# A change to a kernel

A Trainium2 kernel in raw Bass. Each change is traced through the code before it is run; then its result is given, and at the end why.

## The inputs

From the reference program:

~~~python
D_MODEL = 1024
BATCH = 1
SEQ = 2048
DEPTH = 1
CHUNK = 64
D_MIX = D_MODEL
DN_HEADS = 4
DN_HEAD_DIM = 128
DN_WIDTH = DN_HEADS * DN_HEAD_DIM
SHORT_CONV = 4
CONF_WIDTH = D_MIX - DN_WIDTH
CONF_KERNEL = 31
C_IN = 4 * DN_WIDTH + 2 * DN_HEADS + 2 * CONF_WIDTH
N_GROUPS = 4
EXPERTS_PER_GROUP = 8
N_EXPERTS = N_GROUPS * EXPERTS_PER_GROUP
TOP_K = 2
D_EXPERT = 512
MOE_BLOCK = 128
EPS = 1e-6
kernel_name = 'hybrid_deltanet_conformer_hiermoe'
_drawn_inputs = setup_inputs
def setup_inputs(seed: int = 0) -> dict:
    key = jax.random.key(seed)
    ks = jax.random.split(key, 21)
    f32 = jnp.float32
    def nrm(k, shape, scale):
        return jax.random.normal(k, shape, f32) * scale
    def gain(k, shape):
        return 1.0 + 0.01 * jax.random.normal(k, shape, f32)
    x = nrm(ks[0], (BATCH, SEQ, D_MODEL), 1.0)
    norm_mix = gain(ks[1], (DEPTH, D_MODEL))
    w_in = nrm(ks[2], (DEPTH, D_MODEL, C_IN), D_MODEL ** -0.5)
    conv_qkv = nrm(ks[3], (DEPTH, SHORT_CONV, 3 * DN_WIDTH), SHORT_CONV ** -0.5)
    a_log = jnp.log(jax.random.uniform(ks[4], (DEPTH, DN_HEADS), f32, 1.0, 16.0))
    dt = jnp.exp(jax.random.uniform(ks[5], (DEPTH, DN_HEADS), f32, math.log(1e-3), math.log(1e-1)))
    dt_bias = dt + jnp.log(-jnp.expm1(-dt))
    o_norm = gain(ks[6], (DEPTH, DN_HEAD_DIM))
    w_dw = nrm(ks[7], (DEPTH, CONF_KERNEL, CONF_WIDTH), CONF_KERNEL ** -0.5)
    b_dw = nrm(ks[8], (DEPTH, CONF_WIDTH), 0.01)
    ln_g = gain(ks[9], (DEPTH, CONF_WIDTH))
    ln_b = nrm(ks[10], (DEPTH, CONF_WIDTH), 0.01)
    w_out = nrm(ks[11], (DEPTH, D_MIX, D_MODEL), D_MIX ** -0.5)
    norm_ffn = gain(ks[12], (DEPTH, D_MODEL))
    w_rg = nrm(ks[13], (DEPTH, D_MODEL, N_GROUPS), D_MODEL ** -0.5)
    b_rg = nrm(ks[14], (DEPTH, N_GROUPS), 0.01)
    w_re = nrm(ks[15], (DEPTH, D_MODEL, N_EXPERTS), D_MODEL ** -0.5)
    b_re = nrm(ks[16], (DEPTH, N_EXPERTS), 0.01)
    w_gate = nrm(ks[17], (DEPTH, N_EXPERTS, D_MODEL, D_EXPERT), D_MODEL ** -0.5)
    w_up = nrm(ks[18], (DEPTH, N_EXPERTS, D_MODEL, D_EXPERT), D_MODEL ** -0.5)
    w_down = nrm(ks[19], (DEPTH, N_EXPERTS, D_EXPERT, D_MODEL), D_EXPERT ** -0.5)
    norm_final = gain(ks[20], (D_MODEL,))
    return {'x': x, 'norm_mix': norm_mix, 'w_in': w_in, 'conv_qkv': conv_qkv, 'a_log': a_log,
            'dt_bias': dt_bias, 'o_norm': o_norm, 'w_dw': w_dw, 'b_dw': b_dw, 'ln_g': ln_g,
            'ln_b': ln_b, 'w_out': w_out, 'norm_ffn': norm_ffn, 'w_rg': w_rg, 'b_rg': b_rg,
            'w_re': w_re, 'b_re': b_re, 'w_gate': w_gate, 'w_up': w_up, 'w_down': w_down,
            'norm_final': norm_final}
def setup_inputs(seed=0):
    import zlib
    import numpy as np
    out = dict(_drawn_inputs(seed))
    spreads = {}
    factors = {'norm_mix': 2.817,
     'o_norm': 4.316,
     'b_dw': 3.367,
     'ln_g': 4.798,
     'ln_b': 5.158,
     'norm_ffn': 3.16,
     'b_rg': 3.976,
     'b_re': 3.71,
     'norm_final': 5.895}
    for name, (base, spread) in spreads.items():
        noise = np.random.default_rng([zlib.crc32(name.encode()), seed]).standard_normal(out[name].shape)
        drawn = base * np.exp(spread * noise) if base else spread * noise
        out[name] = __import__('jax').numpy.asarray(drawn.astype(out[name].dtype))
    for name, factor in factors.items():
        out[name] = (out[name] * factor).astype(out[name].dtype)
    return out
~~~

## The kernel

This version passes the check below. Parts that the changes do not touch are left out, as marked.

~~~python
from contextlib import ExitStack
import concourse.bass as bass
from concourse import mybir
F32 = mybir.dt.float32
I32 = mybir.dt.int32
U32 = mybir.dt.uint32
ACT = mybir.ActivationFunctionType
ALU = mybir.AluOpType
AX = mybir.AxisListType
P = 128
D = 1024
SEQ = 2048
KD = D // P
H = 4
DN = H * P
CF = D - DN
DN_COLS = 4 * DN + 2 * H
SHORT = 4
G_TOK = 256
NG = SEQ // G_TOK
NT = SEQ // P
LEVELS = 7
EPS = 1e-6
EXP_LN = "natural_log_exp_and_others"
# ... lines 25 to 27 left out
N_GROUPS = 4
EXP_PER_GROUP = 8
N_EXP = N_GROUPS * EXP_PER_GROUP
N_LOGIT = N_GROUPS + N_EXP
C_ID, C_TRI, C_STRICT, C_ONES, C_LVL = 0, 1, 2, 3, 4
N_CONST = 4 + LEVELS
class Signal:
    def __init__(self, sem, per=1, lead=1):
        self.sem, self.per, self.lead = sem, per, lead
    def after(self, eng, rnd, k=None):
        k = self.per if k is None else k
        eng.wait_ge(self.sem, rnd * self.per + k + self.lead)
def bcast(ap, n):
    return ap.unsqueeze(len(ap.shape)).to_broadcast([*ap.shape, n])
def mid(ap, n):
    return ap.unsqueeze(1).to_broadcast([ap.shape[0], n, ap.shape[1]])
def deltanet_pass(nc, ctx, env):
    x, w_in, y_dnT = env["x"], env["w_in"], env["y_dnT"]
    consts, banks = env["consts"], env["banks"]
    own = ctx.enter_context(ExitStack())
    def sb(name, shape, dt=F32):
        return own.enter_context(nc.sbuf_tensor(name, shape, dt))
# ... lines 50 to 63 stand in the diff
    xr = sb("x_rstd", [P, 2])
    hT = sb("hT", [P, KD, G_TOK])
    U = sb("u_raw", [P, 12, G_TOK + SHORT - 1])
    QKV = [sb(f"qkv{i}", [P, 12, G_TOK]) for i in range(2)]
    ZS = [sb(f"silu_z{i}", [P, 2, DN]) for i in range(2)]
# ... lines 69 to 112 left out
    sem = env["sem"]
    PIECES = [(4 * DN, DN_COLS)] + [(n * DN, (n + 1) * DN) for n in range(4)]
    weights_in = [sem(f"p1_weights_in{n}") for n in range(len(PIECES))]
    params_in = sem("p1_params_in")
    x_in = Signal(sem("p1_x_in"), 16)
    y_out = Signal(sem("p1_y_out"), 16)
    once = sem("p1_once")
    bank_full = sem("p1_bank_full")
    bank_taken = sem("p1_bank_taken")
    x_sq = Signal(sem("p1_x_squared"), 2)
    x_ln = Signal(sem("p1_x_ln"))
    x_rs = Signal(sem("p1_x_rstd"))
    x_nrm = Signal(sem("p1_x_normed"), 2)
# ... lines 126 to 131 left out
    z_exp = Signal(sem("p1_z_exp"))
    z_silu = Signal(sem("p1_z_silu"), 3)
# ... lines 134 to 182 left out
    def units(g):
# ... lines 184 to 192 left out
        if g < NG - 1:
            order += ["z0", "z1"]
        return {name: n for n, name in enumerate(order)}
    U_ITER = len(units(1))
    U_FIRST = len(units(-1)) + len(units(0))
    ONCE = 1 + 2 + LEVELS - 2
# ... lines 199 to 205 stand in the diff
                self.bp = (like * U_ITER + U_FIRST - U_ITER) % 2
            else:
                self.base = self.bp = 0 if like < 0 else len(units(-1))
        def bank(self, name):
# ... lines 210 to 215 left out
        def full(self, eng, name):
            eng.wait_ge(bank_full, self.base + self.u[name] + 1 + 1)
        def taken(self, eng, name):
            eng.wait_ge(bank_taken, self.base + self.u[name] + 1 + 1)
    last = Iter(NG - 1, NG - 1)
    last.base, last.bp, last.u = last.base + len(last.u), (last.bp + len(last.u)) % 2, {"y1": 0}
# ... lines 222 to 229 left out
    def tok(g, j=0, n=G_TOK):
        return bass.ds(g * G_TOK + j * P, n)
    def sp(eng):
        eng.dma_start(nm_bc[:, :], env["norm_mix"].partition_broadcast(P)).then_inc(params_in, 16)
        eng.dma_start(convw[:, :, :], env["conv_qkvT"]).then_inc(params_in, 16)
        eng.dma_start(onorm[:, :], env["o_norm"].rearrange("(p a) -> p a", a=1)).then_inc(params_in, 16)
# ... lines 236 to 242 stand in the diff
        def body(it):
# ... lines 244 to 249 stand in the diff
        def store_y(g):
            eng.dma_start(y_dnT[:, tok(g)].rearrange("(h p) t -> p h t", p=P), yT[:, :, :]).then_inc(y_out.sem, 16)
        over_groups(eng, body)
        last.taken(eng, "y1")
        store_y(NG - 1)
    def pe(eng):
        def transposes(it):
            for n in range(4):
                j, half = n // 2, n % 2
                it.open_bank(eng, f"h{n}")
                if half == 0:
                    x_nrm.after(eng, it.g + 1, j + 1)
                for q in range(4):
                    k = half * 4 + q
                    ins = eng.transpose(it.bank(f"h{n}")[:, q * P:(q + 1) * P], xt[:, j, k * P:(k + 1) * P], ident)
                ins.then_inc(bank_full, 1)
        def quarters(it):
# ... lines 267 to 271 left out
            dst = it.bank("ba")
# ... lines 273 to 276 left out
            ins.then_inc(bank_full, 1)
            yield
            for b in range(6):
# ... lines 280 to 282 left out
                dst = it.bank(f"c{b}")
                for q in range(4):
# ... lines 285 to 289 left out
                    if q == 3:
                        ins.then_inc(bank_full, 1)
                    yield
            for j in range(2):
# ... lines 294 to 296 left out
                dst = it.bank(f"z{j}")
                for q in range(4):
# ... lines 299 to 301 left out
                    if q == 3:
                        ins.then_inc(bank_full, 1)
                    yield
        def y_transpose(it, g, j):
# ... lines 306 to 309 left out
            ins.then_inc(bank_full, 1)
# ... lines 311 to 401 left out
        def body(it):
            quarter = quarters(it) if it.fill else iter(())
            fill = lambda: next(quarter, None)
# ... lines 405 to 416 left out
    def act(eng):
        def norm(group):
            eng.wait_ge(x_in.sem, group * 16 + 16 + 1)
# ... lines 420 to 428 left out
        def take_h(it):
            for n in range(4):
                j, half = n // 2, n % 2
# ... lines 432 to 434 left out
        def take(it, name):
            if not it.fill:
                return
            it.full(eng, name)
            src, nxt = it.bank(name), 1 - it.p
            if name == "ba":
                eng.activation(ba[:, :, :], src[:, 0:16].rearrange("p (j c) -> p j c", j=2), ACT.Copy).then_inc(bank_taken, 1)
            elif name[0] == "c":
                b = int(name[1])
                if b == 0:
                    hist.after(eng, it.g)
                eng.activation(U[:, 2 * b:2 * b + 2, SHORT - 1:], src[:, :].rearrange("p (c t) -> p c t", c=2),
                               ACT.Copy).then_inc(bank_taken, 1)
            else:
                j = int(name[1])
                if it.chain and j == 0:
                    y_rows.after(eng, it.g * 2 - 1)
                eng.activation(ZS[nxt][:, j, :], src[:, :], ACT.Copy).then_inc(bank_taken, 1)
# ... lines 453 to 468 left out
        def tile(it, j):
# ... lines 470 to 484 left out
            if j == 0:
# ... lines 486 to 490 left out
                eng.activation(ez[:, :, :], ZS[it.p][:, :, :], ACT.Exp, scale=-1.0).then_inc(z_exp.sem, 1)
# ... lines 492 to 514 left out
            eng.activation(osq[:, :, :], o[:, :, :], ACT.Square).then_inc(o_sq.sem, 1)
# ... lines 516 to 548 left out
        eng.wait_ge(params_in, 16 * 5)
# ... lines 550 to 552 left out
    def dve(eng):
        def normed(group, tiles=(0, 1)):
            x_rs.after(eng, group)
            for j in tiles:
                eng.scalar_tensor_tensor(out=xt[:, j, :], in0=xt[:, j, :], scalar=xr[:, j:j + 1], in1=nm_bc[:, :],
                                         op0=ALU.mult, op1=ALU.mult).then_inc(x_nrm.sem, 1)
        def convolve(it, b, half):
            if not it.fill:
                return
            n = it.g + 1
            dst = QKV[1 - it.p]
            if half == 0:
                it.taken(eng, f"c{b}")
                if b == 0 and it.chain:
                    ks_full.after(eng, it.g * 2 - 1)
            for tap in (2 * half, 2 * half + 1):
                for c in (2 * b, 2 * b + 1):
                    src = U[:, c, tap:tap + G_TOK]
                    w = convw[:, tap, c:c + 1]
                    if tap == 0:
                        eng.tensor_scalar(dst[:, c, :], src, w, None, ALU.mult).then_inc(conv.sem, 1)
                    else:
                        conv.after(eng, n, b * 8 + 2 * (tap - 1) + c % 2 + 1)
                        eng.scalar_tensor_tensor(out=dst[:, c, :], in0=src, scalar=w, in1=dst[:, c, :],
                                                 op0=ALU.mult, op1=ALU.add).then_inc(conv.sem, 1)
            if b == 5 and half == 1:
                eng.tensor_copy(U[:, :, 0:SHORT - 1], U[:, :, G_TOK:]).then_inc(hist.sem, 1)
        def gates_in(it):
            n = it.g + 1
            it.taken(eng, "ba")
            eng.tensor_tensor(ga[:, 0], ba[:, :, H:2 * H], mid(dtb[:, :], 2), ALU.add).then_inc(gate_a.sem, 1)
# ... lines 584 to 586 left out
        def gates_out(it):
# ... lines 588 to 590 left out
            eng.tensor_scalar(ge[:, 0], ge[:, 0], 1.0, None, ALU.add).then_inc(gate_g.sem, 1)
            eng.tensor_tensor(ga[:, 2], ga[:, 2], ge[:, 2], ALU.add).then_inc(gate_g.sem, 1)
            gate_g.after(eng, n, 2)
            eng.reciprocal(beta[p][:, :, :], ge[:, 0]).then_inc(gate_g.sem, 1)
            eng.tensor_tensor(gt[p][:, :, :], ga[:, 2], mid(nega[:, :], 2), ALU.mult).then_inc(gate_g.sem, 1)
        def tile(it, j):
# ... lines 597 to 628 left out
            eng.tensor_tensor(T_[:, :, :], mid(ident, H), Aoff[0][:, :, :], ALU.subtract).then_inc(inv.sem, 1)
            a0T_full.after(eng, T)
            eng.tensor_tensor(M[:, :, :], mid(ident, H), B0, ALU.subtract).then_inc(inv.sem, 1)
            if j == 1:
                convolve(it, 3, 0)
            for l in range(1, LEVELS):
# ... lines 635 to 651 left out
                if j == 0 and l >= 2:
                    convolve(it, (l - 2) // 2, l % 2)
                if j == 1 and l == 1:
                    convolve(it, 3, 1)
                    if it.fill:
                        gates_in(it)
                if j == 1 and 2 <= l <= 5:
# ... lines 659 to 666 stand in the diff
            eng.tensor_tensor(vd[:, :, :], vh[:, :, :], bcast(dec, P), ALU.mult).then_inc(vd_in.sem, 1)
            if j == 0:
                convolve(it, 2, 1)
            o2_full.after(eng, T)
            o_q.after(eng, T)
            eng.tensor_tensor(o[:, :, :], o[:, :, :], B0, ALU.add).then_inc(o_sum.sem, 1)
            ds_full.after(eng, T)
            st_dec.after(eng, T)
            eng.tensor_tensor(S[:, :, :], S[:, :, :], B1, ALU.add).then_inc(state.sem, 1)
# ... lines 676 to 678 left out
            eng.tensor_reduce(oss[:, :], osq[:, :, :], AX.X, ALU.add).then_inc(o_red.sem, 1)
            o_rs.after(eng, T)
            if j == 0:
                eng.wait_ge(bank_full, it.base + 1)
            elif it.y_before:
                it.full(eng, "y1")
            eng.tensor_tensor(Y[j][:, :, :], o[:, :, :], bcast(ors[:, :], P), ALU.mult).then_inc(y_rows.sem, 1)
            y_rows.after(eng, T, 1)
# ... lines 687 to 699 stand in the diff
            eng.tensor_tensor(S[:, :, :], S[:, :, :], bcast(egl, P), ALU.mult).then_inc(st_dec.sem, 1)
        def body(it):
            if it.chain:
# ... lines 703 to 716 left out
        eng.wait_ge(params_in, 16 * 5)
# ... lines 718 to 722 left out
    def pool(eng):
        def tile(it, j):
            T = it.g * 2 + j
            d_exp.after(eng, T)
            eng.tensor_tensor(Du[:, :, :], Du[:, :, :], mid(tri, H), ALU.mult).then_inc(du_mask.sem, 1)
            a_mat.after(eng, T)
            vhat_full.after(eng, T - 1)
            for l in range(LEVELS):
                eng.tensor_tensor(Aoff[l][:, :, :], A[:, :, :], mid(const(C_LVL + l), H), ALU.mult).then_inc(a_lvl.sem, 1)
# ... lines 732 to 736 left out
    def started(name, program):
        def run(eng):
            for s in ahead[name]:
                eng.sem_inc(s.sem if isinstance(s, Signal) else s, 1)
# ... lines 741 to 744 left out
def conformer_pass(nc, ctx, env):
    x, w_in, w_out = env["x"], env["w_in"], env["w_out"]
    consts, banks, eps = env["consts"], env["banks"], env["eps"]
    own = ctx.enter_context(ExitStack())
    def sb(name, shape, dt=F32):
# ... lines 750 to 768 stand in the diff
    hT = sb("hT2", [P, KD, G_TOK])
    sg = sb("glu_sigmoid", [P, CB, G_TOK])
    G = [sb(f"glu{i}", [P, CB, HIST + G_TOK]) for i in range(2)]
    C = [sb(f"conv_out{i}", [P, CB, G_TOK]) for i in range(2)]
# ... lines 773 to 776 left out
    res = sb("residual", [P, 2, D])
    x2 = [sb(f"x_mixed{i}", [P, 2, D]) for i in range(2)]
    x2ss = sb("x_mixed_sumsq", [P, 2])
    x2rs = sb("x_mixed_rstd", [P, 2])
    h2 = sb("h_ffn", [P, 2, D])
    h2T = sb("h_ffnT", [P, KD, G_TOK])
    logits = env["logits"]
    v4 = lambda b: b[:, :].rearrange("p (h n) -> p h n", h=4)
# ... lines 785 to 804 stand in the diff
    hist = Signal(sem("p2_history"))
    ahead = dict(
        sync=[x_in, ydn_in, res_in, x2_out, h2_out],
        tensor=[h_full, glu_full, mean_full, var_full, out_full, h2_full, log_full],
        scalar=[x_sq, x_ln, x_rs, h_taken, h2_taken, c_sq, v_ln, v_rs, silu_c, sigm, x2_sq, x2_ln, x2_rs],
        vector=[x_nrm, h2_nrm, centred, c_nrm, glu, conv, x2_sum, logit, hist],
# ... lines 811 to 813 left out
        def __init__(self, s, parity, steady=False):
# ... lines 815 to 819 left out
    def over_steps(eng, body):
# ... lines 821 to 825 left out
        for s in range(NG - 2, NG + 2):
            body(Step(s, s % 2))
    def tok(g, j=0, n=G_TOK):
        return bass.ds(g * G_TOK + j * P, n)
    def by_tile(dram, g):
        return dram[tok(g), :].rearrange("(j p) d -> p j d", p=P)
# ... lines 832 to 848 stand in the diff
                h_full.after(eng, s + 1)
                load_x(s + 2)
            if it.out:
                if it.steady or s >= 2:
                    x2_sum.after(eng, s - 2)
                eng.dma_start(ydn[:, :, :], env["y_dnT"][:, tok(s - 1)].rearrange("(h p) t -> p h t", p=P)).then_inc(ydn_in.sem, 16)
                eng.dma_start(res[:, :, :], by_tile(x, s - 1)).then_inc(res_in.sem, 16)
            if it.logits:
                h2_nrm.after(eng, s - 2)
                eng.dma_start(by_tile(env["h_rows"], s - 2), h2[:, :, :]).then_inc(h2_out.sem, 16)
            if it.out:
# ... lines 860 to 869 stand in the diff
        def transposes(g, src, full, waits, ready):
            for n in range(4):
# ... lines 872 to 887 stand in the diff
                    ins = eng.matmul(ring[b][:, part * G_TOK:(part + 1) * G_TOK], w_cf[:, k, c * P:(c + 1) * P],
                                     hT[:, k, :], start=(k == 0), stop=(k == KD - 1))
# ... lines 890 to 903 stand in the diff
                    centred.after(eng, s - 2)
                for b in range(CB):
                    ins = eng.matmul(mean_v, mean_w[:, :], C[1 - it.p][:, b, :], start=(b == 0), stop=(b == CB - 1))
                ins.then_inc(mean_full.sem, 1)
# ... lines 908 to 922 stand in the diff
                    v_ln.after(eng, s - 2)
                for b in range(CB):
                    ins = eng.matmul(var_v, mean_w[:, :], csq[:, b, :], start=(b == 0), stop=(b == CB - 1))
                ins.then_inc(var_full.sem, 1)
            if it.proj:
                for b in range(1, 4):
                    glu_unit(it, b)
            def out_tile(j):
                for half in range(2):
                    if j == 1:
                        x2_sum.after(eng, s - 1, half + 1)
                    elif it.steady or s >= 2:
                        x2_sum.after(eng, s - 2, 3 + half)
                    for k in range(KD):
                        y = ydn if k < CB else ycf
                        ins = eng.matmul(outb[half][:, :], y[:, k % CB, j * P:(j + 1) * P],
                                         w_o[:, k, half * HALF:(half + 1) * HALF], start=(k == 0), stop=(k == KD - 1))
                    ins.then_inc(out_full.sem, 1)
# ... lines 941 to 956 stand in the diff
        def x_norm(g):
            x_in.after(eng, g)
            for j in range(2):
                x_sq.after(eng, g, j)
                eng.activation(junk[:, :], xt[:, j, :], ACT.Square, accum_out=xss[:, j:j + 1]).then_inc(x_sq.sem, 1)
            x_sq.after(eng, g)
            eng.activation(xr[:, :], xss[:, :], ACT.Ln, bias=eps[:, 0:1], scale=1.0 / D).then_inc(x_ln.sem, 1)
            x_ln.after(eng, g)
            eng.activation(xr[:, :], xr[:, :], ACT.Exp, scale=-0.5).then_inc(x_rs.sem, 1)
        def take(g, full, dst, sig):
            for n in range(4):
# ... lines 968 to 992 stand in the diff
                eng.activation(vrs[:, :], var_v, ACT.Ln, bias=eps[:, 0:1]).then_inc(v_ln.sem, 1)
                v_ln.after(eng, s - 1)
                eng.activation(vrs[:, :], vrs[:, :], ACT.Exp, scale=-0.5).then_inc(v_rs.sem, 1)
                eng.preload_act_table_set(SILU)
                c_nrm.after(eng, s - 1)
                if it.steady or s >= 2:
# ... lines 999 to 1002 left out
            if it.proj:
                eng.preload_act_table_set(SIGMOID)
                for b in range(CB):
                    glu_full.after(eng, s + 1, b + 1)
# ... lines 1007 to 1024 stand in the diff
        def normed(g):
            x_rs.after(eng, g)
            for j in range(2):
                eng.scalar_tensor_tensor(out=xt[:, j, :], in0=xt[:, j, :], scalar=xr[:, j:j + 1], in1=nm_bc[:, :],
                                         op0=ALU.mult, op1=ALU.mult).then_inc(x_nrm.sem, 1)
        def glu_unit(it, b):
            if not it.proj:
                return
            g = it.s + 1
            sigm.after(eng, g, b + 1)
            if b == 0 and (it.steady or it.s >= 0):
                if it.steady or it.s >= 1:
                    conv.after(eng, it.s - 1)
                hist.after(eng, it.s)
            eng.tensor_tensor(G[1 - it.p][:, b, HIST:], ring[b][:, 0:G_TOK], sg[:, b, :], ALU.mult).then_inc(glu.sem, 1)
        def convolve(it, t0, n):
            if not it.conv:
                return
            src, dst = G[it.p], C[it.p]
            if t0 == 0:
                glu.after(eng, it.s)
                if it.steady or it.s >= 1:
                    hist.after(eng, it.s - 1)
                if it.steady or it.s >= 2:
                    silu_c.after(eng, it.s - 2)
            for tap in range(t0, t0 + n):
                for b in range(CB):
                    w = taps[:, tap, b:b + 1]
                    if tap == 0:
                        ins = eng.tensor_scalar(dst[:, b, :], src[:, b, tap:tap + G_TOK], w, cols[:, 0, b:b + 1],
                                                ALU.mult, ALU.add)
                    else:
                        conv.after(eng, it.s, CB * (tap - 1) + b + 1)
# ... lines 1058 to 1075 stand in the diff
                x2_rs.after(eng, s - 2)
                if it.steady or s >= 3:
                    h2_out.after(eng, s - 3)
                    h2_full.after(eng, s - 3)
                for j in range(2):
                    eng.scalar_tensor_tensor(out=h2[:, j, :], in0=x2[it.p][:, j, :], scalar=x2rs[:, j:j + 1],
                                             in1=nf_bc[:, :], op0=ALU.mult, op1=ALU.mult).then_inc(h2_nrm.sem, 1)
            if it.out:
                mean_full.after(eng, s - 1)
                c = C[1 - it.p]
                eng.tensor_tensor(c[:, :, :], c[:, :, :], mid(mean_v, CB), ALU.subtract).then_inc(centred.sem, 1)
            if it.conv and it.proj:
                glu.after(eng, s)
                if it.steady or s >= 1:
# ... lines 1090 to 1125 stand in the diff
            for s in ahead[name]:
                eng.sem_inc(s.sem, 1)
            program(eng)
        return run
# ... lines 1130 to 1132 left out
SLOTS = N_EXP * SEQ
FAR = -1e30
ENTRY = 2
def router_pass(nc, ctx, env):
    consts, banks, logits = env["consts"], env["banks"], env["logits"]
    own = ctx.enter_context(ExitStack())
    NGr, NE = N_GROUPS, EXP_PER_GROUP
    def sb(name, shape, dt=F32):
        return own.enter_context(nc.sbuf_tensor(name, shape, dt))
# ... lines 1142 to 1164 left out
    fill = sb("r_fill", [P, SLOTS // P + 2, ENTRY], I32)
# ... lines 1166 to 1170 left out
    base = sb("r_base", [P, N_EXP])
    step = sb("r_step", [P, N_EXP])
# ... lines 1173 to 1176 left out
    sem = env["sem"]
# ... lines 1178 to 1186 left out
    def dve(eng):
# ... lines 1188 to 1213 left out
        for k in range(2):
            src = e8 if k == 0 else e8b
# ... lines 1216 to 1271 left out
        src, name = nbf, "nbf"
        for i in range(5):
            s, dst = 1 << i, bs[i % 2]
# ... lines 1275 to 1277 left out
            src, name = dst, f"bs{i}"
        need(name)
        op("base", eng.tensor_tensor(base[:, :], src[:, :], nbf[:, :], ALU.subtract))
# ... lines 1281 to 1285 left out
        op("step", eng.tensor_scalar(step[:, 1:], nbf[:, 0:N_EXP - 1], -float(P), float(SEQ), ALU.mult, ALU.add))
# ... lines 1287 to 1336 left out
def expert_pass(nc, ctx, env):
# ... lines 1338 to 1342 left out
    HALF = D // 2
    def sb(name, shape, dt=F32):
        return own.enter_context(nc.sbuf_tensor(name, shape, dt))
# ... lines 1346 to 1361 left out
    sem = env["sem"]
    w_in = [sem(f"m_weight_halves{k}_in") for k in range(2)]
# ... lines 1364 to 1380 left out
        for i, src in enumerate((env["w_gate"], env["w_up"], env["w_down"])):
# ... lines 1382 to 1438 left out
    def act(eng):
# ... lines 1440 to 1445 left out
        with eng.Fori(0, n_blocks(eng)) as i:
# ... lines 1447 to 1456 left out
            eng.activation(y[:, 0:HALF], bY[0][:, :], ACT.Identity, scale=e_cur[:, 1:2].bitcast(F32)).then_inc(y_a.sem, 1)
    def dve(eng):
# ... lines 1459 to 1467 left out
        with eng.Fori(0, n_blocks(eng)) as i:
# ... lines 1469 to 1487 left out
            eng.tensor_scalar(y[:, HALF:], bY[1][:, :], e_cur[:, 1:2].bitcast(F32), None, ALU.mult).then_inc(y_v.sem, 1)
    def pool(eng):
        def settle():
            eng.sem_inc(steps_begun, 1)
        def entries(slot):
            eng.dma_start(e_far[:, :], env["table"][bass.ds(slot, P), :]).then_inc(ent_in.sem, 16)
        def gather(i):
            e_moved.after(eng, i)
            settle()
            eng.indirect_dma_start(out=xg[:, :], out_offset=None, in_=env["h_rows"][:, :],
                                   in_offset=bass.IndirectOffsetOnAxis(ap=e_next[:, 0:1].bitcast(U32), axis=0)).then_inc(rows_in.sem, 16)
# ... lines 1499 to 1504 left out
        with eng.Fori(0, n_blocks(eng)) as i:
# ... lines 1506 to 1511 left out
            eng.indirect_dma_start(out=env["x_rows"][:, :], out_offset=bass.IndirectOffsetOnAxis(ap=e_cur[:, 0:1].bitcast(U32), axis=0),
                                   in_=y[:, :], in_offset=None, compute_op=ALU.add).then_inc(stored.sem, 16)
# ... lines 1514 to 1527 left out
def final_pass(nc, ctx, env):
    own = ctx.enter_context(ExitStack())
    F = 2
    NF = NT // F
    def sb(name, shape, dt=F32):
        return own.enter_context(nc.sbuf_tensor(name, shape, dt))
    nfin = sb("norm_final_rows", [P, D])
    xf = [sb(f"final_x{n}", [P, F, D]) for n in range(NF)]
    junk = sb("final_junk", [P, D])
    ss = [sb(f"final_sumsq{n}", [P, F]) for n in range(NF)]
    sem = env["sem"]
    w_in, out = sem("f_weight_in"), sem("f_out")
    x_in = [sem(f"f_x_in{n}") for n in range(NF)]
# ... lines 1541 to 1543 left out
    def sp(eng):
        for n in range(NF):
            eng.dma_start(xf[n][:, :, :], rows(env["x_rows"], n)).then_inc(x_in[n], 16)
            if n == 0:
                eng.dma_start(nfin[:, :], env["norm_final"].partition_broadcast(P)).then_inc(w_in, 16)
# ... lines 1549 to 1552 left out
    def act(eng):
        eng.preload_act_table_set(EXP_LN)
        for n in range(NF):
            eng.wait_ge(x_in[n], 16)
            for j in range(F):
                if n or j:
                    eng.wait_ge(sq, F * n + j)
                eng.activation(junk[:, :], xf[n][:, j, :], ACT.Square, accum_out=ss[n][:, j:j + 1]).then_inc(sq, 1)
            eng.wait_ge(sq, F * (n + 1))
            eng.activation(ss[n][:, :], ss[n][:, :], ACT.Ln, bias=env["eps"][:, 0:1], scale=1.0 / D).then_inc(ln, 1)
            eng.wait_ge(ln, n + 1)
            eng.activation(ss[n][:, :], ss[n][:, :], ACT.Exp, scale=-0.5).then_inc(rs, 1)
    def dve(eng):
        eng.wait_ge(w_in, 16)
# ... lines 1567 to 1573 left out
def build(nc, t):
    with ExitStack() as ctx:
        count = [0]
        def sem(name):
            count[0] += 1
            return ctx.enter_context(nc.semaphore(name))
        env = dict(t)
        env["sem"] = sem
        env["consts"] = ctx.enter_context(nc.sbuf_tensor("consts", [P, N_CONST * P], F32))
        env["eps"] = ctx.enter_context(nc.sbuf_tensor("eps", [P, 1], F32))
        env["banks"] = [ctx.enter_context(nc.psum_tensor(f"bank{i}", [P, 512], F32)) for i in range(8)]
        env["consts_in"] = sem("consts_in")
        env["eps_in"] = sem("eps_in")
        env["g_hist0"] = sem("p2_history_of_first")
        env["logits"] = ctx.enter_context(nc.sbuf_tensor("logits", [P, NT, N_LOGIT], F32))
        env["meta"] = ctx.enter_context(nc.sbuf_tensor("block_table", [P, 2 * N_EXP + N_BLOCK + 2], I32))
# ... lines 1590 to 1601 stand in the diff
        passes.append(programs)
        own.close()
        own, programs = expert_pass(nc, ctx, env)
        passes.append(programs)
        own.close()
# ... lines 1607 to 1678 left out
def kernel(**inputs):
# ... lines 1680 to 1704 left out
    t["y_dnT"] = nc.dram_tensor("y_dnT", (DN, SEQ), F32).ap()
# ... lines 1706 to 1713 left out
~~~

## The check

Each version is built for the chip and then run in the instruction-level simulator with its race detector on. The run must end, and the outputs must be finite and agree with the reference within bounds. A version can fail by a data race, a semaphore race, a deadlock, NaN or inf, wrong values, a read of memory that it has not written, or a refusal by the build. The simulator fills memory that was never written with NaN and refuses most reads of bytes that still belong to an earlier tile. The race detector takes semaphore waits and drains, with what follows from them, as order. Queue order serves between TensorE's matmuls and transposes, except in the row-tile case below; on another engine it does not order a compute instruction's write after an earlier compute instruction's read, whatever the distance. It also counts as data races, when nothing orders them, two engines on one PSUM bank and 32-partition quadrant, reads included; two matmuls from different row tiles of one tiling mode into one bank and quadrant; and two Pool instructions in which different Q7 cores both read or both write the same 16 partitions, the cores being counted from each operand's start partition. A wait on an engine's compute instruction covers its earlier compute instructions. Most reads of SBUF or PSUM bytes last written under another tensor's name are refused, padding included.

## Change 1, to the kernel above

~~~diff
--- before.py
+++ after.py
@@ -50,14 +50,13 @@
     def const(c):
         return consts[:, c * P:(c + 1) * P]
     ident, tri, ones = const(C_ID), const(C_TRI), const(C_ONES)
-    w_sb = sb("w_dn", [P, KD, DN_COLS])
-    nm_bc = sb("norm_mix_rows", [P, D])
+    w_sb = env["weights"][:, :].rearrange("p (k c) -> p k c", k=KD)
+    nm_bc, xt = env["norm_mix_rows"], env["x_group"]
     convw = sb("conv_taps", [P, SHORT, 12])
     onorm = sb("o_norm_col", [P, 1])
     dtb = sb("dt_bias_rows", [P, H])
     nega = sb("neg_a_rows", [P, H])
     eps = env["eps"]
-    xt = sb("x_group", [P, 2, D])
     junk = sb("square_junk", [P, D])
     ez = junk[:, :].rearrange("p (j n) -> p j n", j=2)
     xss = sb("x_sumsq", [P, 2])
@@ -199,7 +198,7 @@
     class Iter:
         def __init__(self, g, like):
             self.g, self.p = g, like % 2
-            self.chain, self.fill, self.norm, self.y_before = like >= 0, like < NG - 1, like < NG - 2, like > 0
+            self.chain, self.fill, self.norm, self.y_before = like >= 0, like < NG - 1, like < NG - 1, like > 0
             self.u = units(like)
             if like > 0:
                 self.base = g * U_ITER + (U_FIRST - U_ITER)
@@ -236,7 +235,8 @@
         eng.dma_start(dtb[:, :], env["dt_bias"].partition_broadcast(P)).then_inc(params_in, 16)
         eng.dma_start(nega[:, :], env["a_log"].partition_broadcast(P)).then_inc(params_in, 16)
         def load_x(g):
-            eng.dma_start(xt[:, :, :], x[tok(g), :].rearrange("(j p) d -> p j d", p=P)).then_inc(x_in.sem, 16)
+            eng.dma_start(xt[:, :, :], x[tok(0 if isinstance(g, int) and g == NG else g), :]
+                          .rearrange("(j p) d -> p j d", p=P)).then_inc(x_in.sem, 16)
         load_x(0)
         for piece, (lo, hi) in enumerate(PIECES):
             eng.dma_start(w_sb[:, :, lo:hi], w_in[:, lo:hi].rearrange("(k p) c -> p k c", p=P)).then_inc(weights_in[piece], 16)
@@ -244,6 +244,12 @@
             if it.norm:
                 it.full(eng, "h3")
                 load_x(it.g + 2)
+            if not it.fill:
+                eng.wait_ge(bank_full, it.base + 1)
+                for k in range(KD):
+                    eng.dma_start(env["w_cf"][:, k, :], w_in[k * P:(k + 1) * P, DN_COLS:]).then_inc(env["w_cf_in"], 16)
+                for k in range(KD):
+                    eng.dma_start(env["w_o"][:, k, :], env["w_out"][k * P:(k + 1) * P, :]).then_inc(env["w_o_in"], 16)
             if it.y_before:
                 it.taken(eng, "y1")
                 store_y(it.g - 1)
@@ -659,8 +665,8 @@
                     convolve(it, 4 + (l - 2) // 2, l % 2)
                 if j == 1 and l == 3 and it.fill:
                     gates_out(it)
-                if j == 0 and l == 1:
-                    silu_z(it)
+                if j == 0 and l <= 3:
+                    silu_z(it, l)
                 if l == 3:
                     st_dec_op(T, egl)
             vh_in.after(eng, T)
@@ -687,13 +693,17 @@
             z_silu.after(eng, it.g)
             eng.tensor_tensor(Y[j][:, :, :], Y[j][:, :, :], ZS[it.p][:, j, :].rearrange("p (h n) -> p h n", h=H),
                               ALU.mult).then_inc(y_rows.sem, 1)
-        def silu_z(it):
-            z_exp.after(eng, it.g)
-            eng.tensor_scalar(ez[:, :, :], ez[:, :, :], 1.0, None, ALU.add).then_inc(z_silu.sem, 1)
-            z_silu.after(eng, it.g, 1)
-            eng.reciprocal(ez[:, :, :], ez[:, :, :]).then_inc(z_silu.sem, 1)
-            z_silu.after(eng, it.g, 2)
-            eng.tensor_tensor(ZS[it.p][:, :, :], ZS[it.p][:, :, :], ez[:, :, :], ALU.mult).then_inc(z_silu.sem, 1)
+        def silu_z(it, step):
+            if step == 1:
+                z_exp.after(eng, it.g)
+                ins = eng.tensor_scalar(ez[:, :, :], ez[:, :, :], 1.0, None, ALU.add)
+            else:
+                z_silu.after(eng, it.g, step - 1)
+                if step == 2:
+                    ins = eng.reciprocal(ez[:, :, :], ez[:, :, :])
+                else:
+                    ins = eng.tensor_tensor(ZS[it.p][:, :, :], ZS[it.p][:, :, :], ez[:, :, :], ALU.mult)
+            ins.then_inc(z_silu.sem, 1)
         def st_dec_op(T, egl):
             ks_full.after(eng, T)
             state.after(eng, T - 1)
@@ -750,19 +760,18 @@
         return own.enter_context(nc.sbuf_tensor(name, shape, dt))
     ident = consts[:, C_ID * P:(C_ID + 1) * P]
     ones = consts[:, C_ONES * P:(C_ONES + 1) * P]
+    N_PARAMS = 5
     HIST = CONF_TAPS - 1
     CB = CF // P
     HALF = D // 2
-    w_cf = sb("w_cf", [P, KD, 2 * CF])
-    w_o = sb("w_out_rows", [P, KD, D])
+    w_cf, w_o = env["w_cf"], env["w_o"]
+    nm_bc, xt = env["norm_mix_rows"], env["x_group"]
     w_r = sb("w_router", [P, KD, N_LOGIT])
     b_r = sb("b_router_rows", [P, N_LOGIT])
-    nm_bc = sb("norm_mix_rows2", [P, D])
     nf_bc = sb("norm_ffn_rows", [P, D])
     taps = sb("dw_taps", [P, CONF_TAPS, CB])
     cols = sb("cf_columns", [P, 3, CB])
     mean_w = sb("mean_weights", [P, P])
-    xt = sb("x2_group", [P, 2, D])
     junk = sb("square_junk2", [P, D])
     xss = sb("x2_sumsq", [P, 2])
     xr = sb("x2_rstd", [P, 2])
@@ -785,20 +794,20 @@
     ring, outb, bStat, bLog = banks[0:4], banks[4:6], banks[6], banks[7]
     mean_v, var_v = bStat[:, 0:G_TOK], bStat[:, G_TOK:2 * G_TOK]
     sem = env["sem"]
-    params_in, w_cf_in, w_o_in = sem("p2_params_in"), sem("p2_wcf_in"), sem("p2_wout_in")
+    params_in, w_cf_in, w_o_in = sem("p2_params_in"), env["w_cf_in"], env["w_o_in"]
     mean_w_in = sem("p2_mean_weights")
-    x_in, ydn_in, res_in = Signal(sem("p2_x_in"), 16), Signal(sem("p2_ydn_in"), 16), Signal(sem("p2_res_in"), 16)
+    x_in, ydn_in, res_in = Signal(sem("p2_x_in"), 16, 1 - 16), Signal(sem("p2_ydn_in"), 16), Signal(sem("p2_res_in"), 16)
     x2_out, h2_out = Signal(sem("p2_x2_out"), 16), Signal(sem("p2_h2_out"), 16)
     h_full, glu_full = Signal(sem("p2_h_full"), 4), Signal(sem("p2_glu_full"), 4)
     mean_full, var_full = Signal(sem("p2_mean_full")), Signal(sem("p2_var_full"))
     out_full = Signal(sem("p2_out_full"), 4)
     h2_full, log_full = Signal(sem("p2_h2_full"), 4), Signal(sem("p2_logits_full"))
-    x_sq, x_ln, x_rs = Signal(sem("p2_x_sq"), 2), Signal(sem("p2_x_ln")), Signal(sem("p2_x_rstd"))
+    x_sq, x_ln, x_rs = Signal(sem("p2_x_sq"), 2, 1 - 2), Signal(sem("p2_x_ln"), 1, 0), Signal(sem("p2_x_rstd"), 1, 0)
     h_taken, h2_taken = Signal(sem("p2_h_taken"), 4), Signal(sem("p2_h2_taken"), 4)
     c_sq, v_ln, v_rs = Signal(sem("p2_c_sq")), Signal(sem("p2_v_ln")), Signal(sem("p2_v_rstd"))
     silu_c, sigm = Signal(sem("p2_silu"), 4), Signal(sem("p2_sigmoid"), 4)
     x2_sq, x2_ln, x2_rs = Signal(sem("p2_x2_sq"), 2), Signal(sem("p2_x2_ln")), Signal(sem("p2_x2_rstd"))
-    x_nrm, h2_nrm = Signal(sem("p2_x_normed"), 2), Signal(sem("p2_h2_normed"), 2)
+    x_nrm, h2_nrm = Signal(sem("p2_x_normed"), 2, 1 - 2), Signal(sem("p2_h2_normed"), 2)
     centred, c_nrm = Signal(sem("p2_centred")), Signal(sem("p2_c_normed"))
     glu, conv = Signal(sem("p2_glu"), 4), Signal(sem("p2_conv"), CONF_TAPS * 4)
     x2_sum, logit = Signal(sem("p2_x2_sum"), 4), Signal(sem("p2_logit"))
@@ -832,17 +841,13 @@
     def sp(eng):
         def load_x(g):
             eng.dma_start(xt[:, :, :], by_tile(x, g)).then_inc(x_in.sem, 16)
-        load_x(0)
-        for dst, src in ((nm_bc, env["norm_mix"].partition_broadcast(P)), (nf_bc, env["norm_ffn"].partition_broadcast(P)),
-                         (b_r, env["b_router"].partition_broadcast(P))):
+        h_full.after(eng, 0)
+        load_x(1)
+        for dst, src in ((nf_bc, env["norm_ffn"].partition_broadcast(P)), (b_r, env["b_router"].partition_broadcast(P))):
             eng.dma_start(dst[:, :], src).then_inc(params_in, 16)
         eng.dma_start(taps[:, :, :], env["w_dw"]).then_inc(params_in, 16)
         eng.dma_start(cols[:, :, :], env["cf_cols"]).then_inc(params_in, 16)
         eng.dma_start(w_r[:, :, :], env["w_router"].rearrange("(k p) n -> p k n", p=P)).then_inc(params_in, 16)
-        for k in range(KD):
-            eng.dma_start(w_cf[:, k, :], w_in[k * P:(k + 1) * P, DN_COLS:]).then_inc(w_cf_in, 16)
-        for k in range(KD):
-            eng.dma_start(w_o[:, k, :], w_out[k * P:(k + 1) * P, :]).then_inc(w_o_in, 16)
         def body(it):
             s = it.s
             if it.norm:
@@ -860,10 +865,7 @@
                 x2_sum.after(eng, s - 1)
                 eng.dma_start(by_tile(env["x_rows"], s - 1), x2[1 - it.p][:, :, :]).then_inc(x2_out.sem, 16)
         def first(it):
-            if not it.steady and it.s == -1:
-                h_full.after(eng, 0)
-                load_x(1)
-            else:
+            if it.steady or it.s > -1:
                 body(it)
         over_steps(eng, first)
     def pe(eng):
@@ -872,16 +874,13 @@
                 j, half = n // 2, n % 2
                 for w in waits:
                     w(n)
-                if half == 0:
+                if half == 0 and ready:
                     ready.after(eng, g, j + 1)
                 for q in range(4):
                     k = half * 4 + q
                     ins = eng.transpose(ring[n][:, q * P:(q + 1) * P], src[:, j, k * P:(k + 1) * P], ident)
                 ins.then_inc(full.sem, 1)
         def glu_unit(it, b):
-            g = it.s + 1
-            if it.logits:
-                h2_taken.after(eng, it.s - 2, b + 1)
             for part in range(2):
                 c = b + part * CB
                 for k in range(KD):
@@ -890,14 +889,6 @@
             ins.then_inc(glu_full.sem, 1)
         def body(it):
             s = it.s
-            if it.logits:
-                if it.steady or s <= NG - 2:
-                    free = [lambda n: h_taken.after(eng, s + 1, n + 1)]
-                elif s == NG - 1:
-                    free = [lambda n: glu.after(eng, NG - 1, n + 1)]
-                else:
-                    free = [lambda n: h2_taken.after(eng, s - 3, n + 1)]
-                transposes(s - 2, h2, h2_full, free, h2_nrm)
             if it.out:
                 conv.after(eng, s - 1)
                 if it.steady or s >= 2:
@@ -908,15 +899,6 @@
             if it.proj:
                 h_taken.after(eng, s + 1)
                 glu_unit(it, 0)
-            if it.logits:
-                h2_taken.after(eng, s - 2)
-                if it.steady or s >= 3:
-                    logit.after(eng, s - 3)
-                for j in range(2):
-                    for k in range(KD):
-                        ins = eng.matmul(bLog[:, j * N_LOGIT:(j + 1) * N_LOGIT], h2T[:, k, j * P:(j + 1) * P],
-                                         w_r[:, k, :], start=(k == 0), stop=(k == KD - 1))
-                ins.then_inc(log_full.sem, 1)
             if it.out:
                 c_sq.after(eng, s - 1)
                 if it.steady or s >= 2:
@@ -941,16 +923,32 @@
             if it.out:
                 if not it.steady and s == 1:
                     eng.wait_ge(w_o_in, 16 * KD)
+                    eng.wait_ge(params_in, 16 * N_PARAMS)
                 ydn_in.after(eng, s - 1)
                 silu_c.after(eng, s - 1)
                 out_tile(0)
-            if it.norm:
-                transposes(s + 2, xt, h_full, [lambda n: glu.after(eng, s + 1, n + 1)], x_nrm)
+            if it.logits:
+                free = (lambda n: glu.after(eng, s + 1, n + 1)) if it.proj else (lambda n: h2_taken.after(eng, s - 3, n + 1))
+                transposes(s - 2, h2, h2_full, [free], h2_nrm)
             if it.out:
                 out_tile(1)
-        eng.wait_ge(params_in, 16 * 6)
+            if it.norm:
+                if it.logits:
+                    free = lambda n: h2_taken.after(eng, s - 2, n + 1)
+                else:
+                    free = lambda n: glu.after(eng, s + 1, n + 1)
+                transposes(s + 2, xt, h_full, [free], x_nrm)
+            if it.logits:
+                h2_taken.after(eng, s - 2)
+                if it.steady or s >= 3:
+                    logit.after(eng, s - 3)
+                for j in range(2):
+                    for k in range(KD):
+                        ins = eng.matmul(bLog[:, j * N_LOGIT:(j + 1) * N_LOGIT], h2T[:, k, j * P:(j + 1) * P],
+                                         w_r[:, k, :], start=(k == 0), stop=(k == KD - 1))
+                ins.then_inc(log_full.sem, 1)
         eng.wait_ge(mean_w_in, 1)
-        transposes(0, xt, h_full, [], x_nrm)
+        transposes(0, xt, h_full, [], None)
         eng.wait_ge(w_cf_in, 16 * KD)
         over_steps(eng, body)
     def act(eng):
@@ -968,25 +966,26 @@
                 j, half = n // 2, n % 2
                 full.after(eng, g, n + 1)
                 eng.activation(dst[:, 4 * half:4 * half + 4, j * P:(j + 1) * P], v4(ring[n]), ACT.Copy).then_inc(sig.sem, 1)
+        def square_x2(it, j):
+            g = it.s - 1
+            x2_sum.after(eng, g, 2 * j + 2)
+            x2_sq.after(eng, g, j)
+            if it.logits and j == 0:
+                x2_rs.after(eng, g - 1)
+            eng.activation(junk[:, :], x2[1 - it.p][:, j, :], ACT.Square, accum_out=x2ss[:, j:j + 1]).then_inc(x2_sq.sem, 1)
         def body(it):
             s = it.s
-            if not it.steady and s == -1:
-                eng.preload_act_table_set(EXP_LN)
-                x_norm(1)
             if it.logits:
                 x2_sq.after(eng, s - 2)
                 eng.activation(x2rs[:, :], x2ss[:, :], ACT.Ln, bias=eps[:, 0:1], scale=1.0 / D).then_inc(x2_ln.sem, 1)
                 x2_ln.after(eng, s - 2)
                 eng.activation(x2rs[:, :], x2rs[:, :], ACT.Exp, scale=-0.5).then_inc(x2_rs.sem, 1)
-            if it.norm and (it.steady or s != -1):
-                x_norm(s + 2)
-            if it.logits:
-                if it.steady or s >= 3:
-                    log_full.after(eng, s - 3)
-                take(s - 2, h2_full, h2T, h2_taken)
             if it.out:
                 centred.after(eng, s - 1)
                 eng.activation(csq[:, :, :], C[1 - it.p][:, :, :], ACT.Square).then_inc(c_sq.sem, 1)
+            if it.norm:
+                x_norm(s + 2)
+            if it.out:
                 var_full.after(eng, s - 1)
                 if it.steady or s >= 2:
                     c_nrm.after(eng, s - 2)
@@ -1007,18 +1006,18 @@
                     if it.conv:
                         glu.after(eng, s, b + 1)
                     eng.activation(sg[:, b, :], ring[b][:, G_TOK:], ACT.Sigmoid).then_inc(sigm.sem, 1)
+            eng.preload_act_table_set(EXP_LN)
+            if it.logits:
+                if it.steady or s >= 3:
+                    log_full.after(eng, s - 3)
+                take(s - 2, h2_full, h2T, h2_taken)
+            if it.out:
+                square_x2(it, 0)
             if it.norm:
                 take(s + 2, h_full, hT, h_taken)
-            eng.preload_act_table_set(EXP_LN)
             if it.out:
-                for j in range(2):
-                    x2_sum.after(eng, s - 1, 2 * j + 2)
-                    x2_sq.after(eng, s - 1, j)
-                    if it.logits and j == 0:
-                        x2_rs.after(eng, s - 2)
-                    eng.activation(junk[:, :], x2[1 - it.p][:, j, :], ACT.Square, accum_out=x2ss[:, j:j + 1]).then_inc(x2_sq.sem, 1)
+                square_x2(it, 1)
         eng.preload_act_table_set(EXP_LN)
-        x_norm(0)
         take(0, h_full, hT, h_taken)
         over_steps(eng, body)
     def dve(eng):
@@ -1058,18 +1057,17 @@
                         ins = eng.scalar_tensor_tensor(out=dst[:, b, :], in0=src[:, b, tap:tap + G_TOK], scalar=w,
                                                        in1=dst[:, b, :], op0=ALU.mult, op1=ALU.add)
                     ins.then_inc(conv.sem, 1)
-        def add_residual(it, j):
+        def add_residual(it, j, half):
             if not it.out:
                 return
             g = it.s - 1
-            if j == 0:
+            if j == 0 and half == 0:
                 res_in.after(eng, g)
                 if it.steady or it.s >= 3:
                     x2_out.after(eng, g - 2)
-            for half in range(2):
-                out_full.after(eng, g, 2 * j + half + 1)
-                cs = slice(half * HALF, (half + 1) * HALF)
-                eng.tensor_tensor(x2[1 - it.p][:, j, cs], outb[half][:, :], res[:, j, cs], ALU.add).then_inc(x2_sum.sem, 1)
+            out_full.after(eng, g, 2 * j + half + 1)
+            cs = slice(half * HALF, (half + 1) * HALF)
+            eng.tensor_tensor(x2[1 - it.p][:, j, cs], outb[half][:, :], res[:, j, cs], ALU.add).then_inc(x2_sum.sem, 1)
         def body(it):
             s = it.s
             if it.logits:
@@ -1090,36 +1088,37 @@
                     conv.after(eng, s - 1)
                 eng.tensor_copy(G[1 - it.p][:, :, 0:HIST], G[it.p][:, :, G_TOK:]).then_inc(hist.sem, 1)
             convolve(it, 0, 4)
-            if it.logits:
-                log_full.after(eng, s - 2)
-                eng.tensor_tensor(logits[:, bass.ds((s - 2) * 2, 2), :],
-                                  bLog[:, 0:2 * N_LOGIT].rearrange("p (j n) -> p j n", j=2), mid(b_r[:, :], 2),
-                                  ALU.add).then_inc(logit.sem, 1)
+            glu_unit(it, 0)
             if it.out:
                 v_rs.after(eng, s - 1)
                 c = C[1 - it.p]
                 centred.after(eng, s - 1)
                 eng.tensor_tensor(c[:, :, :], c[:, :, :], mid(vrs[:, :], CB), ALU.mult).then_inc(c_nrm.sem, 1)
             convolve(it, 4, 4)
-            glu_unit(it, 0)
+            glu_unit(it, 1)
             convolve(it, 8, 4)
-            glu_unit(it, 1)
-            convolve(it, 12, 3)
             glu_unit(it, 2)
             if it.norm:
                 normed(s + 2)
-            convolve(it, 15, 5)
+            convolve(it, 12, 3)
             glu_unit(it, 3)
-            convolve(it, 20, 4)
-            add_residual(it, 0)
-            convolve(it, 24, 4)
-            add_residual(it, 1)
+            convolve(it, 15, 4)
+            add_residual(it, 0, 0)
+            convolve(it, 19, 4)
+            add_residual(it, 0, 1)
+            convolve(it, 23, 5)
+            add_residual(it, 1, 0)
             convolve(it, 28, 3)
+            add_residual(it, 1, 1)
+            if it.logits:
+                log_full.after(eng, s - 2)
+                eng.tensor_tensor(logits[:, bass.ds((s - 2) * 2, 2), :],
+                                  bLog[:, 0:2 * N_LOGIT].rearrange("p (j n) -> p j n", j=2), mid(b_r[:, :], 2),
+                                  ALU.add).then_inc(logit.sem, 1)
         eng.memset(G[0][:, :, 0:HIST], 0.0).then_inc(env["g_hist0"], 1)
         eng.wait_ge(env["g_hist0"], 1)
         eng.tensor_scalar(mean_w[:, :], ones, 1.0 / CF, None, ALU.mult).then_inc(mean_w_in, 1)
-        eng.wait_ge(params_in, 16 * 6)
-        normed(0)
+        eng.wait_ge(params_in, 16 * N_PARAMS)
         over_steps(eng, body)
     def started(name, program):
         def run(eng):
@@ -1590,12 +1589,21 @@
         over = [sem(f"pass{n}_over") for n in range(1, 5)]
         block = ctx.enter_context(nc.Block())
         passes = []
+        shared = ctx.enter_context(ExitStack())
+        env["weights"] = shared.enter_context(nc.sbuf_tensor("mixer_weights", [P, KD * DN_COLS], F32))
+        half = KD * 2 * CF
+        env["w_cf"] = env["weights"][:, 0:half].rearrange("p (k c) -> p k c", k=KD)
+        env["w_o"] = env["weights"][:, half:half + KD * D].rearrange("p (k c) -> p k c", k=KD)
+        env["norm_mix_rows"] = shared.enter_context(nc.sbuf_tensor("norm_mix_rows", [P, D], F32))
+        env["x_group"] = shared.enter_context(nc.sbuf_tensor("x_group", [P, 2, D], F32))
+        env["w_cf_in"], env["w_o_in"] = sem("p2_wcf_in"), sem("p2_wout_in")
         own, programs = deltanet_pass(nc, ctx, env)
         passes.append(programs)
         own.close()
         own, programs = conformer_pass(nc, ctx, env)
         passes.append(programs)
         own.close()
+        shared.close()
         weights = ctx.enter_context(ExitStack())
         env["expert_w"] = [weights.enter_context(nc.sbuf_tensor(f"expert_w{k}", [P, 3, KD * 512], F32)) for k in range(2)]
         own, programs = router_pass(nc, ctx, env)
~~~

### Trace

1. The hunks in diff order.
- Pass 1 setup: `w_sb`, `nm_bc` and `xt` become views of the shared tensors `mixer_weights`, `norm_mix_rows` and `x_group`.
- `Iter.norm` becomes true for like < NG-1.
- Pass 1 `sp`: `load_x(NG)` reads tokens 0. In the last group, 8+8 DMAs go into `w_cf` and `w_o`, on `w_cf_in` and `w_o_in`.
- Pass 1 DVE: `silu_z` is split over l = 1, 2, 3.
- Pass 2 setup: shared views; `N_PARAMS = 5`; leads of `x_in`, `x_sq`, `x_ln`, `x_rs` and `x_nrm` lowered by one group.
- Pass 2 `sp`: first load is group 1; one parameter and the weight DMAs are removed.
- Pass 2 PE: h2 transposes and the router matmuls move late; the `h2_taken` wait leaves `glu_unit`; ring waits change.
- Pass 2 ACT: `x_norm`, both `take` calls and `square_x2` are reordered.
- Pass 2 DVE: `add_residual` is split by half; the logits op moves last; each `glu_unit` moves earlier among the convolution pieces.
- `build`: the shared stack opens before pass 1 and closes after pass 2.

2. Do the views fit? `mixer_weights` has 8*2056 = 16448 floats per partition. `w_cf` takes 8*1024 = 8192 and `w_o` takes 8*1024 = 8192, ending at 16384, which is inside. The source `w_in[..., DN_COLS:]` is 3080-2056 = 1024 wide. Pass 2 grows by 64 floats, 256 bytes, which is small. The name is the same for the pass 1 and pass 2 uses, so no foreign-name read arises.

3. Can the early `w_cf` DMA overwrite weights that pass 1 still reads? `if not it.fill:` selects group 7, and `eng.wait_ge(bank_full, it.base + 1)` counts one lead plus every unit before group 7. Reads of `w_sb` sit in `quarters`, run only with `it.fill`, and their units end with `z1` of group 6. TensorE completes matmuls in order, as the Trainium skill states on its TensorE page, so that count covers them. PE had waited for the old weight DMAs, subject to the left-out lines of `quarters`. Closed by that `wait_ge`.

4. Does pass 1 make the normed group 0? In group 6, `load_x(8)` follows `h3` (group 7 transposed), and `g == NG` picks tokens 0. ACT `norm(8)` waits 8*16+16+1 = 145, which is nine loads plus the lead. The calls of `norm` and `normed` inside the bodies are left out; with `norm` true they would treat group 6 as group 5 was treated. The pass boundary that orders `xt` before pass 2's PE read is also left out.

5. Does the split `silu_z` keep its chain? l = 1 waits `z_exp`, l = 2 waits `z_silu` 1 and l = 3 waits 2. That gives three increments per group, as `Signal(..., 3)` expects. Whether ACT waits on `z_silu` before something that DVE needs at l = 2 or 3 lies in left-out lines.

6. The lowered leads, with the first round now 1 and each semaphore begun at 1 by `ahead`. `x_in.after(1)` is 16+16-15 = 17, reached by one load. `x_sq.after(1, 0)` is 2+0-1 = 1, `x_sq.after(1)` is 3, `x_ln.after(1)` and `x_rs.after(1)` are 2, and `x_nrm.after(1, 1)` is 2. All match. Parameters: `nf_bc`, `b_r`, `taps`, `cols`, `w_r` are five. DVE waits for 80, PE waits for 80 at s = 1, before `w_r` is first read at s = 2. These close.

7. Ring banks. Step s has glu(s+1), then h2(s-2) after `glu.after(s+1, n+1)`, then x(s+2) after `h2_taken.after(s-2, n+1)`, and the next step's glu waits `h_taken`. At s = 7, 8 and 9, where `proj` is false, h2 waits `h2_taken.after(s-3, n+1)`. DVE's `glu` increment follows its own `sigm` wait, so it covers ACT's read too. `h2T` is protected by `log_full.after(s-3)`, and `hT` by ACT's four `glu_full` waits. No unordered pair is found here.

8. The moved `glu_unit` calls: does each DVE wait have a producer that DVE does not itself hold back? The new DVE order in a step is:
- `convolve(it, 0, 4)`
- `glu_unit(it, 0)`, beginning with `sigm.after(eng, g, b + 1)`, where g = s+1
- `v_rs.after(eng, s - 1)`, then the multiply with `.then_inc(c_nrm.sem, 1)`.

ACT's order in the same step, with these lines unchanged, is: `vrs` Ln and Exp incrementing `v_rs`, `eng.preload_act_table_set(SILU)`, `c_nrm.after(eng, s - 1)`, the Silu part, and then `if it.proj:` with `.then_inc(sigm.sem, 1)`. So `sigm` of this step comes after ACT's wait for `c_nrm` of this step, while DVE puts `c_nrm` after its wait for `sigm`.

9. By hand, s = -1: no `out`; ACT goes to the sigmoids of group 0, and `sigm` goes from 1 to 5. DVE's `glu_unit` waits 0*4+1+1 = 2 and onward to 5. All are met. s = 0: still no `out`; the sigmoids of group 1 bring `sigm` to 9, and DVE's waits 6 to 9 are met.

s = 1: `out` holds (the `w_o_in` wait under `it.out` names s == 1) and `proj` holds, with group 2 projected. DVE issues the centring after `mean_full(0)`, the history copy and the first four taps of group 1, then `sigm.after(eng, 2, 1)`, which needs 2*4+1+1 = 10. The semaphore stands at 9. ACT squares `centred`, runs `x_norm(3)`, takes `var_full(0)`, makes `v_rs` and waits `c_nrm.after(eng, 0)`, needing 0+1+1 = 2. The semaphore stands at its lead of 1.

10. Could anything else break the circle? `c_nrm` rises only at DVE's multiply, which follows the blocked wait in DVE's program. `sigm` rises only at the sigmoid activation. The left-out ACT lines 999 to 1002 stand after the `c_nrm` wait, so they cannot release it. Each engine runs its own stream and stops at an unmet wait. `glu_unit` returns early only if `not it.proj`, and `proj` is true at s = 1, since each x group g up to 7 must be projected at step g-1. Before the change, `c_nrm` preceded `glu_unit(it, 0)`, so ACT was released first. The move closes the cycle.

11. The remaining places: `add_residual` gives counts 1 to 4 in the order (0,0), (0,1), (1,0), (1,1), and `out_tile` waits on `half + 1` and `3 + half`, which agree. PE's h2 transposes before `out_tile(1)` need `glu` 4, issued by DVE before `add_residual(it, 0, 0)`. Table loads: `x_norm` and the x2 Ln run with `EXP_LN` loaded at the end of each step. None of these fails before s = 1 of pass 2.

12. Weighing: the only fault found is certain on every schedule, since both waits are met in program order. At s = 1 of the conformer pass, DVE waits for `sigm` 10 and ACT waits for `c_nrm` 2, each held by the other. PE and `sp` then starve behind them. Nothing printed fails earlier; the unseen body lines of pass 1 are the remaining doubt. The forecast is a deadlock.

Verdict before the run: it deadlocks (chance of passing: 3 in 100).

### Result

The version deadlocked.

~~~text
DeadlockException: Deadlock detected!
simulate(): machine quiescent with 52 timeline(s) still parked — deadlock:
  core 0 I-11056: parked on SemWait { wait: SyncWait { sync_type: semaphore, id: 193, ant_name: Some("p2_silu"), wait_mode: sem_ge_imm, wait_value: Some(5), wait_reg: None }, receive_overhead_ns: 29 }
  core 0 I-2661: parked on SemWait { wait: SyncWait { sync_type: semaphore, id: 194, ant_name: Some("p2_sigmoid"), wait_mode: sem_ge_imm, wait_value: Some(10), wait_reg: None }, receive_overhead_ns: 11 }
  core 0 I-5044: parked on SemWait { wait: SyncWait { sync_type: semaphore, id: 204, ant_name: Some("p2_x2_sum"), wait_mode: sem_ge_imm, wait_value: Some(5), wait_reg: None }, receive_overhead_ns: 0 }
[cut]
~~~

## Trying a fix

Steps 8 to 10 found this. The printed `p2_sigmoid` wait for 10 is DVE's in `glu_unit(it, 0)` at s = 1; the `p2_silu` wait for 5 fits PE's starved `out_tile(0)`. The `c_nrm` wait is not visible before the cut. A repair must put the `c_nrm` multiply before that first `sigm` wait.

~~~diff
--- before.py
+++ after.py
@@ -1089,5 +1089,4 @@
                 eng.tensor_copy(G[1 - it.p][:, :, 0:HIST], G[it.p][:, :, G_TOK:]).then_inc(hist.sem, 1)
             convolve(it, 0, 4)
-            glu_unit(it, 0)
             if it.out:
                 v_rs.after(eng, s - 1)
@@ -1095,4 +1094,5 @@
                 centred.after(eng, s - 1)
                 eng.tensor_tensor(c[:, :, :], c[:, :, :], mid(vrs[:, :], CB), ALU.mult).then_inc(c_nrm.sem, 1)
+            glu_unit(it, 0)
             convolve(it, 4, 4)
             glu_unit(it, 1)
~~~

DVE now raises `c_nrm` before it asks for `sigm`, and `v_rs` depends only on centring, `csq` and the variance matmuls, so ACT reaches the sigmoids. The four `glu` increments keep their order and counts, and no tensor grows. The later waits on `x2_sum`, `h2_taken` and `log_full` show no second circle. The remaining risk is a race that the deadlock hid, chiefly in the left-out pass 1 lines around `junk` and `xt`. Chance of passing: 84 in 100.

The patched version passed the check.

The run confirms that moving the one call ends the deadlock and that no race had been hidden by it; the patched version was not run on a chip. The patch cures the fault and gives up only the place of `glu_unit(it, 0)` ahead of the `c_nrm` multiply; the call still stands one convolution piece earlier than before the change. "A repair must put the `c_nrm` multiply before that first `sigm` wait" is too strict: the circle would also open if ACT issued the sigmoids ahead of its `c_nrm` wait, which was not tried. The forecast's "`v_rs` depends only on centring" and what follows is too narrow: ACT also runs `x_norm(s + 2)`, with its `x_in` wait, before the `vrs` lines.

## Why change 1 failed

The deciding rule is program order: an engine that stops at an unmet wait cannot issue an increment that stands later in its program. The Trainium skill's architecture page gives each engine its own instruction stream synchronised by semaphores, and its page on hangs names unsatisfiable waits as a cause, so a chip would hang too (not run). Before the change, DVE issued the `c_nrm` multiply ahead of its first `sigm` wait.

The trace in hindsight. The forecast was right, and by the real cause. Steps 8 and 9 decided it: step 8 set the two program orders side by side, and step 9 did the counting at s = 1.

Steps 3, 4 and 5 leaned on left-out lines: the bodies of `quarters`, the pass 1 `norm` and `normed` calls, and ACT's use of `z_silu`. The deadlock in pass 2 shows that the run got past pass 1. The patched version keeps the shared buffers, the lowered leads and the split `silu_z`, so the simulator accepts them; it says nothing of the chip. No second fault showed.

To carry over. When a wait on another engine's result is moved earlier in an engine's program, list the increments it now precedes and check whether the other engine needs one of them, directly or through a third engine, before it can produce that result. Do so at the first step where both branches are active.
